# A change to a kernel

A Trainium2 kernel in raw Bass. Each change is traced through the code before it is run; then its result is given, and at the end why.

## The inputs

From the reference program:

~~~python
D_MODEL = 1024
BATCH = 1
SEQ = 512
DEPTH = 2
GRID_W = 64
CTX_LEN = 256
N_MIXERS = 2
N_GLA_LAYERS = (DEPTH + 1) // 2
N_MLA_LAYERS = DEPTH // 2
EPS = 1e-6
GLA_HEADS = 4
GLA_DK = D_MODEL // 2 // GLA_HEADS
GLA_DV = D_MODEL // GLA_HEADS
GLA_GATE_RANK = 16
GLA_GATE_NORMALIZER = 16.0
GLA_CHUNK = 64
GLA_IN = 2 * GLA_HEADS * GLA_DK + 2 * GLA_HEADS * GLA_DV
MLA_HEADS = 8
MLA_NOPE = 128
MLA_ROPE = 64
MLA_QK = MLA_NOPE + MLA_ROPE
MLA_V = 128
MLA_Q_RANK = 384
MLA_KV_RANK = 256
MLA_DOWN = MLA_Q_RANK + MLA_KV_RANK + MLA_ROPE
ROPE_THETA = 10000.0
ROPE_FREQS = MLA_ROPE // 4
Q_BLOCK = 128
D_FF = 2816
CONV_W = 3
HEAD_DIM = 64
SWA_Q_HEADS = 8
SWA_KV_HEADS = 2
WINDOW = 128
BLOCK = 128
DIFF_HEADS = 4
DIFF_QK_DIM = 64
DIFF_V_DIM = 2 * DIFF_QK_DIM
D_FF_2 = ((8 * D_MODEL // 3 + 127) // 128) * 128
CONV_WIDTH = 3
NEG = -1e30
SWA_Q = SWA_Q_HEADS * HEAD_DIM
SWA_KV = SWA_KV_HEADS * HEAD_DIM
DIFF_Q = DIFF_HEADS * 2 * DIFF_QK_DIM
DIFF_V = DIFF_HEADS * DIFF_V_DIM
def setup_inputs(seed=0):
    out = dict(first_inputs(seed))
    for name, value in second_inputs(seed + 1).items():
        if name != "x":
            out[name + "_2"] = value
    return out
def setup_inputs(seed=0):
    import zlib
    import numpy as np
    out = dict(_drawn_inputs(seed))
    spreads = {}
    factors = {'gla_gate_b': 4.126,
     'gla_out_norm': 4.358,
     'mla_q_lora_norm': 8.0,
     'mla_kv_lora_norm': 3.168,
     'mla_q_norm': 8.0,
     'mla_k_norm': 8.0,
     'ffn_conv_b': 3.029,
     'qn_a_2': 8.0,
     'kn_a_2': 8.0,
     'sink_2': 8.0,
     'qn_b_2': 5.516,
     'kn_b_2': 5.922,
     'lk2_2': 4.175,
     'subln_2': 3.916,
     'g_ffn_2': 3.25,
     'conv_b_2': 4.673}
    for name, (base, spread) in spreads.items():
        noise = np.random.default_rng([zlib.crc32(name.encode()), seed]).standard_normal(out[name].shape)
        drawn = base * np.exp(spread * noise) if base else spread * noise
        out[name] = __import__('jax').numpy.asarray(drawn.astype(out[name].dtype))
    for name, factor in factors.items():
        out[name] = (out[name] * factor).astype(out[name].dtype)
    return out
~~~

## The kernel

This version passes the check below. Parts that the changes do not touch are left out, as marked.

~~~python
from contextlib import ExitStack
import numpy as np
import concourse.bass as bass
from concourse import mybir
F32 = mybir.dt.float32
F32R = mybir.dt.float32r
I32 = mybir.dt.int32
ALU = mybir.AluOpType
ACT = mybir.ActivationFunctionType
AX = mybir.AxisListType
P = 128
D = 1024
# ... lines 13 to 15 left out
SEG_X, SEG_C = (0, NX), (NX, NT)
ALL, ONLY_X = (SEG_X, SEG_C), (SEG_X,)
# ... lines 18 to 84 left out
        self.sems, self.n, self.passed = sems, {k: 0 for k in sems}, []
    def at(self, name, lag=0, on=None):
        v = self.n[name] - lag
        return (self.sems[on or name], v) if v > 0 else None
    def next(self, name, by=1):
        self.n[name] += by
        return self.at(name)
# ... lines 92 to 202 left out
def mla_specs(QN0, QR0, MK0, MV0):
# ... lines 204 to 207 left out
    s += [dict(kind="norm", latent="kv", k=2, dmas=1, segs=ALL, half=False, dim=P, gain="kn_nope",
# ... lines 209 to 221 left out
def build(nc, A, out):
    ctx = ExitStack()
    with ctx:
# ... lines 225 to 229 left out
        T = as_loaded.enter_context(nc.sbuf_tensor("temps", [P, 6, NT], F32))
# ... lines 231 to 238 left out
        WL = sb("w_lo", [P, RING], F32R)
# ... lines 240 to 280 left out
        PS = ctx.enter_context(nc.psum_tensor("psum", [P, 8, 512], F32))
# ... lines 282 to 289 left out
        def pieces(segs):
# ... lines 291 to 294 left out
            return ((0, HALF), (HALF, HALF)) if segs is ALL else ((0, NX),)
        def width(segs):
            return NT if segs is ALL else NX
        def lin_at(t, segs, slots, upper=0):
            if segs in (SHIFTED, SHIFTED_X) and slots == 4:
                return raw_tile(ALL if segs is SHIFTED else ONLY_X, t - FFN_T[segs is SHIFTED_X])
            if segs is SHIFTED or segs is SHIFTED_X:
                a = t % slots * 1024 + (128 if segs is SHIFTED else 256)
                return PSF[:, a:a + segs[0][1]]
            if segs is ALL:
                return pair((t + upper + (2 if FFN_T[0] <= t < FFN_T[0] + 60 else 0)) % slots)
            if slots == 4:
                return PS[:, upper + (t - FFN_T[1] + 3) % 4, :]
            return PS[:, (2 * t - upper - FFN_T[1] + 3) % 4, :] if upper else PS[:, 2 * (t % 2), :]
# ... lines 309 to 353 left out
        UP_ROWS = {ALL: raw_rows(lambda k, lo: RAW_WIDE(8 * lo + k), NX, NT, 48, 1),
# ... lines 355 to 361 left out
        def raw_sum(segs):
            return pair(2) if segs is ALL else PS[:, 7, :]
        def raw_tile(segs, j):
            if segs is ALL:
# ... lines 366 to 372 left out
        def up_at(t, segs):
            return lin_at(t, segs, 4, 4 if segs is ONLY_X and t < FFN_T[1] + 60 else 0)
# ... lines 375 to 381 left out
        QA0, KA0, VA0, QB0, KB0, VB0, PT2, E2 = 8192, 10240, 10752, 11264, 13312, 15360, 17408, 19456
        names = """setup_dma x_in0 x_in1 x_in2 x_in3 x_in4 x_in5 x_in6 x_in7 pc_dma w_in0 w_in1 w_in2 w_in3 w_in4 w_in5 ada_in0 ada_in1 ada_in2 ada_in3 ada_in4 ada_in5 ada_in6 ada_in7 rows_in rows_silu block_in0 block_in1 block_in2 block_in3 late_in0 late_in1 out_dma w2_dma
            vt_in ready act_own dve_own w_hi w_lo lin_done free_a free_v
            tr_done cs_made ada_done ada_turned rows_made mod_made res_sq sq_added sum_done rs_made t_made h_hi h_done
            vt_done z_shared z_done z_taken l_made b_made exps_made ends_made ks_made lk_made qk_made q2_made kt_done kt_made sc_done mt_made
            state_done upd o_done o_taken sq_made on_made ot_done ot_taken gated u_made silu_made prod_made act_hi act_ready
            tail_sum tail_rs tail_made rot_in0 rot_in1 kpe_in rope_made down_taken key_taken v_done v_even v_odd up_taken lat_sq lat_sum kpe_squared cn_done kpe_made
            pool_own qk_split tail_hi tail_lo nm_made e_made p_made tp_done pt_made pv_done factor_made y_scaled y_hi y_done od_made
            lam_in lam_sum lam_exp sub_rs zero_made raw_hi raw_done raw_scaled dve_gate""".split()
        sems = {n: ctx.enter_context(nc.semaphore(n)) for n in names}
        def conv_col(kind, l, tap, part, half, i):
            if kind == 1:
                return v_("conv_w", l * 132 + tap * 44 + part * FT + half * FH + i)
            return v_("conv_w2", l * 66 + tap * FT + half * FH + i)
        def bias_col(kind, l, part, half, i):
            if kind == 1:
                return v_("conv_b", l * 44 + part * FT + half * FH + i)
            return v_("conv_b2", l * 22 + half * FH + i)
        GLA_ORDER = [[4, 5, 0, 1, 2, 3], [5, 4, 3, 2, 1, 0]]
        def gla_tile(h, j):
            return AF[:, W0 + (h % 2 * 8 + j) * NT:W0 + (h % 2 * 8 + j + 1) * NT]
        def gate_sums(h, d):
            return gla_tile(h, 4 + d) if h else T[:, 4 + d, :]
        def key_gates(h, d):
            return gla_tile(h, 2 + d) if h else T[:, 2 + d, :]
        def log_gate(h, d):
            if h == 0:
                return key_gates(0, d)
            if h == 1:
                return (ADA_IN[:, 0:NT], SQSUM[:, :])[d]
            return f_(QK0 + (h - 2 + 4 * d) * NT, NT)
        def keys(h, d):
            return key_gates(h, d)
        def queries(h, d):
            return gla_tile(h, d) if h else gate_sums(h, d)
        def decay(h, kind):
            return DEC[:, h % 2, kind * 2 * NCH:(kind + 1) * 2 * NCH].rearrange("p (d c) -> p d c", d=2)
        def tile_decay(h):
            return DEC[:, h % 2, 6 * NCH:7 * NCH].rearrange("p (d t) -> p d t", d=2)
        def gla_value_bank(u, r):
            return PS[:, ((4, 5, 6, 7, 2, 3), (0, 1, 4, 5, 6, 7))[u][r], :]
        def r_tile(h, v):
            return R0 + (2 * h + v) * NT
        def y_tile(h, v):
            return QK0 + (h + 4 * v) * NT
        def ffn_sum(t):
            return pair((t + (2 if t == FFN_T[0] else 0)) % 4)
        def work(d):
            return PSF[:, 2560 + d * NT:2560 + (d + 1) * NT]
        def turned(h, v):
            return PSF[:, v * NT:(v + 1) * NT] if h == GH - 1 else work(v)
        def normed_piece(t):
            return T[:, 4 + t // 3, t % 3 * 256:t % 3 * 256 + 256]
        def mixed(h):
            return AF[:, W0 + (h % 2 * 8 + 6) * NT:W0 + (h % 2 * 8 + 8) * NT].rearrange("p (a n) -> p a n", a=2)[:, :, NT // 2:NT]
        GATED = [T[:, 2, :], ADA_IN[:, 0:NT]]
        STATE = [T[:, 3, 0:512], SQSUM[:, 0:512]]
        LATENTS = ((3, NX, LC0, 384, CNQ0), (2, NT, LC0 + 3 * NX, 256, CN0), (1, NT, LC0 + 3 * NX + 2 * NT, 64, None))
        E1 = [T[:, 2 + n, :] for n in range(4)]
        KV_ROOT, KPE_ROOT, KPE_SQ = (f_(a, NT) for a in (6144, 9216, 8448))
        KV_BUFS = [X[:, 3 * t:3 * t + 3, NX:NT] for t in range(2)]
        def thirds(ap):
            return ap.rearrange("p (a b) -> p a b", a=3)
# ... lines 445 to 450 stand in the diff
            return PS[:, (2, 3, 0, 1)[i % 4], :]
        def value_ready(i):
            return (sems["lin_done"], V_T + 1 + i // 6) if i % 6 == 5 else (sems["v_done"], i + int(i < 5))
        def value_rows(i):
            return f_(MV0 + i % 6 * D + i // 6 * NX, NX)
        def down_latent(m):
            return f_(LC0 + (m * NX if m < 3 else 3 * NX + (m - 3) * NT), NX if m < 3 else NT)
        def down_shift(m):
            return ST[:, 48 + 2 * m:50 + 2 * m]
        MLA_ROPES, ROPES, ROPE_LAG = 5, 13, 4
        MLA_TAILS = 20
        KPE_TURNED = f_(8448, NX)
        ROTATED = [ADA_IN[:, 0:NX], ADA_IN[:, NX:2 * NX]]
        KPE_HIGH = XR[:, 0:3, NX:NT]
        def key_high(h):
            return high_r((6144, 8192)[h // 2 % 2] + h % 2 * NT, NT)
        def query_high(h):
            return high_r((2048, 3072)[h // 2 % 2] + h % 2 * NX, NX)
        def rope_high(g):
            return high_r((7680, 9728)[g % 2], NX)
        PT1 = [AF[:, PT0 + i * NT:PT0 + (i + 1) * NT] for i in range(4)]
        PTB = AF[:, PT2:PT2 + 2048].rearrange("p (t q) -> p t q", q=NX)
        BAND = 9
        def band_bank(n):
            return 4 + 2 * (n % 2)
        def square_high(n):
            return TR[:, 2 * (n % 2):2 * (n % 2) + 2, NX:NT]
        def square_low(n):
            return TR[:, n % 2, 0:NX]
        SCALED_AFTER = 12
        NORMED = X[:, 2:4, NX:NT]
        FACTOR = [f_(E2 + q * 1024 + NX, NX) for q in (0, 3)]
        def one_over_sums(q):
            return f_(E2 + (1 + q // 2) * 1024 + 6 * P + q % 2 * P, P)
        def band_step(n):
            return 2 * (n - BAND) if BAND <= n < 18 else None
        def window(q):
            return max(0, q - 1), min(3, q + 1) - max(0, q - 1) + 1
        block = ctx.enter_context(nc.Block())
        const, weights = A["const"], A["weights"]
        NFIX = [C_FIX + i * PC for i in range(4)]
        @block.sync
        def _(sp):
            C = Counts(sems)
            def load(t):
                if FREED[t] > 0:
                    sp.wait_ge(sems["lin_done"], FREED[t])
                src = weights[START[t]:START[t + 1]].rearrange("(p n) -> p n", p=P)
                sp.dma_start(raw(t), src).then_inc(*C.out(f"w_in{t % N_IN}", 16))
            sp.dma_start(VT[:, :], A["vectors"]).then_inc(*C.out("vt_in", 16))
            xt = A["xt"].rearrange("p (k n) -> p k n", n=NT)
            for k in range(DT):
                sp.dma_start(X[:, k, :], xt[:, k, :]).then_inc(*C.out(f"x_in{k}", 16))
            def load_ada(k):
                sp.dma_start(ada_weights(k), A["ada_first"][k]).then_inc(*C.out(f"ada_in{k}", 16))
            def load_block(b):
                if b >= 4:
                    sp.wait_ge(sems["mod_made"], FIRST + b - 3)
                sp.dma_start(ada_block(b), A["ada"][b]).then_inc(*C.out(f"block_in{b % 4}", 16))
            load_ada(0)
            load(0)
            load_ada(1)
            load(1)
            load(2)
# ... lines 515 to 557 left out
            pool.wait_ge(sems["lin_done"], FFN_T[0] + 2)
# ... lines 559 to 577 left out
                    pool.wait_ge(sems["lin_done"], V_T + 2)
# ... lines 579 to 599 left out
        def _(pe):
# ... lines 601 to 604 left out
            def linear(n, segs, hi, lo, free, slots, ready=None, between=None, upper=0, inside=None, freed=None):
                tiles = range(C.n["lin_done"], C.n["lin_done"] + n)
                for t in tiles:
                    if inside is None:
                        pe.wait_ge(sems["w_lo"], t + 1)
                    wait(pe, C.at(free, lag=slots - 1) if freed is None else freed or None)
                    C.n[free] += 1
                n_k = ROWS[tiles[0]]
                for k in range(n_k):
# ... lines 614 to 616 left out
                    for t in tiles:
                        if inside is not None and k == 0:
                            pe.wait_ge(sems["w_lo"], t + 1)
                        for a, (w, x) in enumerate(((w_hi(t), hi), (w_hi(t), lo), (w_lo(t), hi))):
                            for s, m in pieces(segs):
                                last = mm(lin_at(t, segs, slots, upper)[:, s:s + m], w[:, c], x(k, s, m),
# ... lines 623 to 633 left out
            def norm_sum(segs, at=None):
                dst = at if at is not None else ffn_sum(C.n["lin_done"]) if segs is ALL else PS[:, 4, :]
# ... lines 636 to 660 left out
            def first_sum():
                for k in (0, 1, 2, 7, 3):
# ... lines 663 to 666 left out
                    for s, n in pieces(ALL):
# ... lines 668 to 679 left out
            linear(3, ALL, hi, lo, "free_a", 4, progress("h_done", 8), inside=ahead_of)
            def values_tile(u, c):
                t = C.n["lin_done"]
                pe.wait_ge(sems["w_lo"], t + 1)
                for r in range(NTT):
                    if c == 0:
                        if u == 0 and r == 4:
                            pe.wait_ge(*C.at("free_a", lag=1))
                        if u == 1 and r == 0:
                            pe.wait_ge(*C.at("free_a"))
# ... lines 690 to 712 left out
            for m in range(2, 24):
# ... lines 714 to 718 left out
                linear(1, ALL, hi, lo, "free_a", 2)
# ... lines 720 to 726 left out
            pe.wait_ge(*C.at("free_a"))
# ... lines 728 to 747 left out
                def at(d, t):
                    return PS[:, d, t * P:(t + 1) * P] if t < 4 else PS[:, 2, d * 256 + (t - 4) * P:d * 256 + (t - 3) * P]
# ... lines 750 to 812 left out
            residual(ALL, lambda k, a, n: r_(y_tile(k // 2, k % 2) + a, n), lambda k, a, n: r_(r_tile(k // 2, k % 2) + a, n),
# ... lines 814 to 816 left out
            def ffn(segs, raw=False):
                nt = width(segs)
                hi, lo = (raw_hi, raw_lo) if raw else (wide_of(0), wide_of(1)) if segs is ALL else (hi_of(nt), lo_of(nt))
# ... lines 820 to 824 left out
                else:
                    shifted, rows = SHIFTED if segs is ALL else SHIFTED_X, UP_ROWS[segs]
# ... lines 827 to 832 left out
                    for n, count in enumerate((0, 1, 2, 3) if segs is ALL else (0, 0, 3, 3)):
                        freed = (sems["up_taken"], base + count) if count else ()
                        linear(1, segs, hi, lo, "free_v", 4, progress("h_done", 8) if n == 0 else None, upper=upper, freed=freed)
                for half in range(2):
                    for m in range((1 if raw else FIRST_RAW + 4) * (half == 0), 2 * FH):
                        linear(1, segs, hi, lo, "free_v", 4, upper=upper)
                    residual(segs, a_hi, a_lo, progress("act_ready", FH))
            ffn(ALL)
            class Tail:
                def __init__(self):
                    self.n = 0
                def stage2(self, spec, behind):
                    par = self.n % 2
                    self.n += 1
                    pe.wait_ge(*C.at("free_a", lag=behind))
                    wait(pe, C.at("tail_sum", lag=1, on="tail_made"))
                    dst = flat(2 + par)
                    if spec["kind"] == "norm":
                        if spec["segs"] is ALL:
                            dst = pair(2 + par)
                        for s, n in pieces(spec["segs"]):
                            last = mm(dst[:, s:s + n], blk if spec["half"] else ones, T[:, par, s:s + n], start=True, stop=True)
                    else:
                        for t in range(width(spec["segs"]) // P):
                            last = pe.transpose(dst[:, t * P:(t + 1) * P], T[:, par, t * P:(t + 1) * P], ident)
                    last.then_inc(*C.out("tail_sum"))
            def pipeline(specs, lin, beside):
                tail = Tail()
                for n in range(len(specs) + 1):
                    if n < len(specs):
                        lin(n, specs[n])
                    else:
                        beside()
                    if n >= 1:
                        tail.stage2(specs[n - 1], int(n < len(specs)))
            wide_hi, wide_lo = raw_of(DOWN_ROWS, 0), raw_of(DOWN_ROWS, 1)
            pe.wait_ge(*C.at("free_v", lag=1))
            linear(1, SHIFTED_X, wide_hi, wide_lo, "down_taken", 2, progress("raw_done", 8),
                   between=lambda k: norm_sum(ALL, pair(2)) if k == 6 else None)
            def latent_sum(m):
                if m == 2:
                    pe.wait_ge(*C.next("kpe_squared"))
                    pe.wait_ge(sems["rs_made"], ROOTS_AHEAD + 1)
                else:
                    pe.wait_ge(*C.next("lat_sum"))
                segs = ONLY_X if m == 0 else ALL
                dst = PS[:, 4, :] if m == 0 else pair(2)
                src = KPE_SQ if m == 2 else SQSUM
                for s, n in pieces(segs):
                    last = mm(dst[:, s:s + n], blk if m == 2 else ones, src[:, s:s + n], start=True, stop=True)
                last.then_inc(*C.out("sum_done"))
            for m in range(1, 6):
                linear(1, SHIFTED_X if m < 3 else SHIFTED, wide_hi, wide_lo, "down_taken", 2)
                if m == 3:
                    latent_sum(0)
            C.n["free_a"] += 6
            latent_sum(1)
            specs = mla_specs(QN0, QR0, MK0, MV0)
            def lin(n, s):
                if n == 0:
                    pe.wait_ge(*C.next("cn_done", 3))
                if n == 12:
                    pe.wait_ge(*C.next("cn_done", 2))
                if s["latent"] == "q":
# ... lines 897 to 902 stand in the diff
                if n == 1:
                    pe.wait_ge(sems["rs_made"], ROOTS_AHEAD + 2)
            def value_row(i):
# ... lines 906 to 911 stand in the diff
                    pe.wait_ge(sems["v_odd" if i % 2 else "v_even"], i // 2 - 1)
                a = CN0 + i % 6 * P
                for k in range(2):
                    w = slice(k * NX, (k + 1) * NX)
                    rows_hi, rows_lo = r_(a + k * NT, P), r_(a + 1536 + k * NT, P)
                    mm(value_bank(i), rows_hi, w_hi(t)[:, w], start=(k == 0), stop=False)
                    mm(value_bank(i), rows_lo, w_hi(t)[:, w], start=False, stop=False)
                    last = mm(value_bank(i), rows_hi, w_lo(t)[:, w], start=False, stop=(k == 1))
                last.then_inc(*C.out("lin_done" if i % 6 == 5 else "v_done"))
            def first_values():
                value_row(0)
                value_row(1)
            pipeline(specs, lin, first_values)
            VM = AF[:, MV0:MV0 + 6 * D].rearrange("p (t v) -> p t v", v=D)
            first = C.n["nm_made"]
            def block_of(n):
                return 2 * (n // 8) + n % 2, n // 2 % 4
            def plain(n):
                h, q = block_of(n)
                if n % 8 == 0:
                    pe.wait_ge(sems["qk_split"], 6 + 5 * (h // 2))
                if n >= 2:
                    pe.wait_ge(sems["e_made"], n - 1)
                q_hi, q_lo = query_high(h)[:, q * P:(q + 1) * P], head_r(QN0 + h * NX + q * P, P)
                for a, m in ((0, NX), (NX, NC_)):
                    dst, k_hi, k_lo = flat(2 + n % 2)[:, a:a + m], key_high(h)[:, a:a + m], head_r(MK0 + h * NT + a, m)
                    mm(dst, q_hi, k_hi, start=True, stop=False)
                    mm(dst, q_hi, k_lo, start=False, stop=False)
                    mm(dst, q_lo, k_hi, start=False, stop=False)
            def rotated(p):
                h, q = block_of(2 * p)
                q_hi, q_lo = rope_high(h // 2)[:, q * P:(q + 1) * P], head_r(QR0 + h // 2 * NX + q * P, P)
                for a, m in ((0, NX), (NX, NC_)):
                    k_hi, k_lo = KPE_HIGH[:, a // NC_:(a + m) // NC_, :], thirds(head_r(KPE0, NT))[:, a // NC_:(a + m) // NC_, :]
                    for j, (x, w) in enumerate(((q_hi, k_hi), (q_hi, k_lo), (q_lo, k_hi))):
                        for n in (2 * p, 2 * p + 1):
                            rows = slice(64 * (n % 2), 64 * (n % 2) + 64)
                            last = mm(flat(2 + n % 2)[:, a:a + m].rearrange("p (a b) -> p a b", b=NC_), x[rows], w[rows],
                                      start=False, stop=j == 2)
                last.then_inc(*C.out("sc_done"))
            def turn(n):
                pe.wait_ge(sems["p_made"], n + 1)
                if n:
                    pe.wait_ge(sems["pt_made"], n)
                for t in range(6):
                    last = pe.transpose(flat(0)[:, t * P:(t + 1) * P], E1[n % 4][:, t * P:(t + 1) * P], ident)
                last.then_inc(*C.out("tp_done"))
            def values(n):
                h, q = block_of(n)
                pe.wait_ge(sems["pt_made"], n + 1)
                if q == 0 and h >= 2:
                    pe.wait_ge(sems["y_done"], h - 1)
                for t in range(6):
                    last = mm(PS[:, 2 + h % 2, q * P:(q + 1) * P], VM[:, t, h * P:(h + 1) * P], PT1[n % 4][:, t * P:(t + 1) * P],
                              start=(t == 0), stop=(t == 5))
                if q == 3:
                    last.then_inc(*C.out("pv_done"))
            for i in range(2, 6):
                value_row(i)
            pe.wait_ge(*C.at("tail_sum", on="tail_made"))
            pe.wait_ge(sems["rope_made"], MLA_ROPES)
            plain(0)
            plain(1)
            rotated(0)
# ... lines 976 to 999 left out
            for l in range(2):
# ... lines 1001 to 1004 left out
                first, t0 = C.n["free_a"], C.n["lin_done"]
# ... lines 1006 to 1009 left out
                        pe.wait_ge(sems["tail_rs"], normed + sum(s["kind"] == "norm" for s in specs[:n + 1]))
                    else:
                        pe.wait_ge(sems["tail_made"], tails + n + 1)
                def tail(n):
# ... lines 1014 to 1019 left out
                    else:
                        pe.wait_ge(sems["free_a"], first + n + 1)
# ... lines 1022 to 1087 left out
                    def at(k):
                        if n == 0 and k == 3:
                            sums()
                        if p is not None:
                            if k == 1:
                                scores(p)
                                scores(p + 1)
                                values(p - 2)
                                values(p - 1)
                            if k == 4:
                                turn(p)
                        if n == 17 and k == 3:
                            wide_scores(0)
                        if n and k == (6 if p is None else 5):
                            tail(n - 1)
                        if n == 17 and k == 6:
                            wide_scores(1)
                        if p is not None and k == 7:
                            turn(p + 1)
                    return at
                ready = progress("raw_done", 8)
                for n in range(18):
                    linear(1, ONLY_X, raw_hi, raw_lo, "free_a", 2, ready if n == 0 else None, between(n), t0)
# ... lines 1111 to 1169 left out
        def _(act):
            C = Counts(sems)
            eps = CF[:, C_LAM + 5:C_LAM + 6]
            def step(out_, in_, func, signal, after=None, **kw):
                wait(act, after or C.before_last())
                act.activation(out_, in_, func, **kw).then_inc(*C.out(signal))
# ... lines 1176 to 1192 left out
            def norm(segs, shift, dim=D, splits=((2, 2),)):
                t, nt = C.n["lin_done"], width(segs)
                act.wait_ge(*C.next("sum_done"))
                inverse_root(T[:, 2, 0:nt], ffn_sum(t) if segs is ALL else PS[:, 4, :], dim, "rs_made")
# ... lines 1197 to 1207 left out
            def up_norm(segs, shift):
# ... lines 1209 to 1213 left out
                for k in range(DT):
                    act.wait_ge(*C.next("t_made"))
                    for s in segs:
                        to = wide_of(0)(k, s[0], seg_n(s)) if segs is ALL else hi_of(NX)(k, s[0], seg_n(s))
# ... lines 1218 to 1251 left out
            def square(m, x, nt, added, ready):
# ... lines 1253 to 1255 left out
                step(T[:, 4 + m % 2, 0:nt] if m else SQSUM[:, 0:nt], x, ACT.Square, "res_sq")
            def ffn_up(kind, l, half, segs):
                nt = width(segs)
                for i in range(FH):
                    raw = kind == 2
                    for part in range(2):
# ... lines 1262 to 1266 left out
                        if kind == 1 or part == 0:
# ... lines 1268 to 1270 left out
                            elif half == 0 and 2 * i + part < FIRST_RAW:
                                src = raw_taken_to(segs, 2 * i + part)
                                act.wait_ge(*C.next("up_taken"))
                                if i == part == 0:
                                    act.wait_ge(sems["h_done"], (3 if segs is ALL else 4) * DT)
# ... lines 1276 to 1305 left out
            for k in range(DT):
                act.wait_ge(*C.next(f"x_in{k}", 16))
                step(FIRST_SQ[k], X[:, k, :], ACT.Square, "res_sq")
# ... lines 1309 to 1315 left out
            norm(ALL, mod_shift(0, 0), splits=((-1, 1), (0, 2), (5, 3)))
# ... lines 1317 to 1342 left out
            for m in range(25):
# ... lines 1344 to 1350 left out
                src = lin_at(t, ALL, 4 if m < 3 else 2)
                if m == 17:
                    act.wait_ge(sems["mod_made"], FIRST + MIX_BLOCKS)
                if m == 0:
                    step(f_(Z1_0, NT), src, ACT.Identity, "free_a", bias=v_("gate_one"))
                elif m <= 8:
                    step(f_(QK0 + (m - 1) * NT, NT), src, ACT.Copy, "free_a")
                else:
                    step(f_(R0 + (m - 17) * NT, NT), src, ACT.Silu, "free_a")
# ... lines 1360 to 1377 left out
                act.wait_ge(*C.next("kt_done"))
                for d in range(2):
                    step(gla_tile(h, 4 + d), work(d), ACT.Copy, "kt_made")
            def high(h):
                for v in range(2):
                    act.wait_ge(*C.next("gated"))
                    step(r_(y_tile(h, v), NT), GATED[v], ACT.Copy, "h_hi")
            def taken(h):
                act.wait_ge(*C.next("o_done"))
                for n in range(2):
                    step(T[:, 4 + n, :], PSF[:, n * NT:(n + 1) * NT], ACT.Copy, "o_taken")
            def squared_out():
                for t in range(NTT):
                    scrap = (SQSUM, T[:, 3])[t % 2][:, 512:768]
                    step(scrap, normed_piece(t), ACT.Square, "sq_made", after=C.at("o_taken") if t == 0 else None,
                         accum_out=ST[:, t:t + 1])
            def normed():
                step(ST[:, 8:8 + NTT], ST[:, 0:NTT], ACT.Ln, "act_own", after=C.at("sq_made"), scale=1.0 / 256, bias=eps)
                step(ST[:, 8:8 + NTT], ST[:, 8:8 + NTT], ACT.Exp, "act_own", after=C.at("act_own"), scale=-0.5)
                for t in range(NTT):
                    step(normed_piece(t), normed_piece(t), ACT.Identity, "on_made", after=C.at("act_own") if t == 0 else None,
                         scale=ST[:, 8 + t:9 + t])
            def turned_out(h, v):
                if v == 0:
                    act.wait_ge(*C.next("ot_done"))
                    act.wait_ge(sems["h_done"], DT + 2 * h)
                step(GATED[v], work(v), ACT.Identity, "ot_taken", scale=v_("gla_norm", v))
            keys_turned(0)
            for h in range(GH):
                early = h + 2 < GH
                if early:
                    key_exponential(h + 1, 0)
                    query_exponential(h + 1, 0)
                    key_exponential(h + 1, 1)
                    softplus(h + 2)
                if h:
                    normed()
                if h + 1 < GH and not early:
                    key_exponential(h + 1, 0)
                    query_exponential(h + 1, 0)
                if h:
                    turned_out(h - 1, 0)
                if h + 1 < GH and not early:
                    key_exponential(h + 1, 1)
                if h + 1 < GH:
                    chunk_ends(h + 1)
                if h:
                    turned_out(h - 1, 1)
                if h + 1 < GH:
                    query_exponential(h + 1, 1)
                taken(h)
                if h + 1 < GH:
                    keys_turned(h + 1)
                if h:
                    high(h - 1)
                squared_out()
            normed()
            high(GH - 1)
            residual(ALL, True, UP_ROWS[ALL])
            ffn(1, 0, ALL, mod_shift(0, 1), gain=DOWN_ROWS)
            def pipeline(specs, slots, latents):
                for n in range(len(specs) + 1):
                    latents(n)
                    if n < len(specs):
# ... lines 1442 to 1449 stand in the diff
                            src = lin_at(t, ONLY_X, slots)
                            step(T[:, par, 0:NX], src, ACT.Square, "act_own")
                            step(T[:, 2 + par, 0:NX], src, ACT.Copy, "free_a")
                    if n >= 1:
                        par, sp_ = (n - 1) % 2, specs[n - 1]
                        C.n["tail_sum"] += 1
                        if sp_["kind"] == "norm":
                            act.wait_ge(*C.at("tail_sum"))
                            nt = width(sp_["segs"])
                            src = pair(2 + par) if sp_["segs"] is ALL else PS[:, 4 + 2 * par, :]
                            inverse_root(T[:, 4 + par, 0:nt], src, sp_["dim"], "tail_rs")
            load_set(LN_EXP_SET)
            act.wait_ge(*C.next("sum_done"))
            inverse_root(DOWN_RS, thirds(pair(2)), D, "rs_made")
            def squares(m):
                n_t, nt, base, _, _ = LATENTS[m]
                wait(act, C.at("free_a"))
                for t in range(n_t):
                    step(KPE_SQ if m == 2 else T[:, t, 0:nt], f_(base + t * nt, nt), ACT.Square, "kpe_squared" if m == 2 else "lat_sq")
            def latent_root(m):
                act.wait_ge(*C.next("sum_done"))
                inverse_root((T[:, 4, 0:NX], KV_ROOT, KPE_ROOT)[m], PS[:, 4, :] if m == 0 else pair(2), LATENTS[m][3], "rs_made")
            def latent_high(m):
                n_t, nt, _, _, dst = LATENTS[m]
                for t in range(n_t):
                    act.wait_ge(*C.next("t_made"))
                    if m:
                        step(thirds(r_(dst + t * nt, nt)), KV_BUFS[t], ACT.Copy, "h_hi")
                    else:
                        step(r_(dst + t * nt, nt), T[:, 3 if t % 2 == 0 else 5, 0:nt], ACT.Copy, "h_hi")
            def latents(n):
                if n == 0:
                    latent_root(1)
                if n == 1:
                    latent_root(2)
                if n == 2:
                    latent_high(1)
                if n == 20:
                    ahead()
                    value_row(0)
            def value_row(i):
                act.wait_ge(*value_ready(i))
                step(value_rows(i), value_bank(i), ACT.Copy, "v_even")
            for m in range(6):
                ahead()
                act.wait_ge(*C.next("down_taken"))
                segs = ONLY_X if m < 3 else ALL
                for s in segs:
                    part = down_latent(m)[:, s[0]:s[1]]
                    step(part, part, ACT.Identity, "free_a" if s is segs[-1] else "act_own",
                         bias=down_shift(m)[:, 1:2] if s is SEG_C else down_shift(m)[:, 0:1])
                if m == 2:
                    squares(0)
                if m == 3:
                    latent_root(0)
                    latent_high(0)
                if m == 4:
                    squares(1)
            squares(2)
            pipeline(mla_specs(QN0, QR0, MK0, MV0), 2, latents)
            SC = float(192) ** -0.5
            def exps(n):
                b = n % 2
                act.wait_ge(*C.next("nm_made"))
# ... lines 1514 to 1541 left out
            for l in range(2):
# ... lines 1543 to 1547 left out
                def squared(n):
# ... lines 1549 to 1551 left out
                    step(T[:, n % 2, 0:NX], T[:, 2 + n % 2, 0:NX], ACT.Square if specs[n]["kind"] == "norm" else ACT.Copy, "free_a")
                    if specs[n]["kind"] == "norm":
                        step(square_high(n), halves(T[:, n % 2, 0:NX]), ACT.Copy, "tail_hi", after=C.at("free_a"))
# ... lines 1555 to 1626 left out
                def taken(j):
                    act.wait_ge(*C.next("pv_done"))
                    if j == 3:
                        step(T[:, 1, 0:NX], PS[:, 2, :], ACT.Square, "od_made")
                    step(T[:, 0, 0:NX], PS[:, 2, :], ACT.Copy, "act_own")
                    if j < 3:
                        step(T[:, 1, 0:NX], PS[:, 2, :], ACT.Square, "od_made")
# ... lines 1634 to 1658 left out
        def _(dve):
            C = Counts(sems)
            def step(op, signal, *args, after=None, **kw):
                wait(dve, after or C.before_last())
                op(*args, **kw).then_inc(*C.out(signal))
# ... lines 1664 to 1674 left out
            def up_norm(segs, gain, shift):
# ... lines 1676 to 1685 left out
                    dve.wait_ge(sems["lin_done"], t + j + 1)
# ... lines 1687 to 1689 left out
                for k in range(DT):
# ... lines 1691 to 1693 left out
                    for s in segs:
                        hi, lo = [wide_of(n)(k, s[0], seg_n(s)) if segs is ALL else (hi_of, lo_of)[n](NX)(k, s[0], seg_n(s)) for n in range(2)]
# ... lines 1696 to 1730 left out
            def residual(segs, gate, squares, upper=0, rows=None):
                nt = width(segs)
                for m in range(8):
# ... lines 1734 to 1741 left out
                    for s in segs:
                        x = X[:, m, s[0]:s[1]]
                        step(stt, "free_v" if s is segs[-1] else "dve_own", x, lin_at(t, segs, 4, upper)[:, s[0]:s[1]], gate(m, s), x,
# ... lines 1745 to 1768 left out
            def ffn_up(kind, l, half, segs):
                nt = width(segs)
                for i in range(FH):
                    raw = kind == 2
                    for part in range(2):
# ... lines 1774 to 1779 left out
                        if raw and part == 0:
                            dve.wait_ge(*C.at("lin_done"))
                            src = SCALED[i % 2]
                            step(tt, "raw_scaled", halves(src), halves(lin_at(t, segs, 4)), RS, ALU.mult)
# ... lines 1784 to 1791 left out
                    else:
                        step(tt, "free_v", T[:, 3, 0:nt], lin_at(t, segs, 4), T[:, 2, 0:nt], ALU.mult)
# ... lines 1794 to 1798 left out
            def ffn(kind, l, segs, gain, shift, gate, last=False, next_gain=None):
# ... lines 1800 to 1803 left out
                for half in range(2):
                    ffn_up(kind, l, half, segs)
                    if half == 1 and segs is ALL:
# ... lines 1807 to 1847 left out
            def first_scaled(k):
                for s in ALL:
                    step(stt, "t_made" if s is SEG_C else "dve_own", T[:, (0, 1, 3)[k % 3], s[0]:s[1]], X[:, k, s[0]:s[1]],
                         gain(k, s), T[:, 2, s[0]:s[1]], ALU.mult, ALU.mult)
            def first_low(k):
                dve.wait_ge(*C.next("h_hi"))
                for s in ALL:
# ... lines 1855 to 1970 left out
                step(tt, "h_done", r_(r_tile(h, v), NT), GATED[v], r_(y_tile(h, v), NT).bitcast(F32), ALU.subtract)
            decayed_key(0, 0)
            decayed_key(0, 1)
            far_decays(0)
            dve.wait_ge(*C.next("exps_made", 2))
            for d in range(2):
                decayed_queries(0, d)
            dve.wait_ge(sems["lin_done"], 25)
            scaled_keys(0)
            for d in range(2):
                lifted_keys(0, d)
            ahead()
            gains(0, 1)
            for h in range(GH):
                ahead_of = h + 1 < GH
                if h >= 2:
                    gated(h - 2, (1,))
                masked(h, h >= 2)
                update(h, 0)
                update(h, 1)
                late = h == GH - 2
                if late:
                    running_sum(h + 1, 0)
                elif ahead_of:
                    log_gates(h + 2)
                update(h, 2)
                if late:
                    running_sum(h + 1, 1)
                elif ahead_of:
                    decayed_key(h + 1, 0)
                update(h, 3)
                if ahead_of:
                    decayed_key(h + 1, 0 if late else 1)
                if h and ahead_of:
                    gated(h - 1, (0,))
                update(h, 4)
                if late:
                    decayed_key(h + 1, 1)
                if ahead_of:
                    decayed(h + 1)
                else:
                    gated(h - 1)
                    for v in range(2):
                        low(h - 1, v)
            gated(GH - 1)
            for v in range(2):
                low(GH - 1, v)
            residual(ALL, mod_col(0, 16), True, 1, UP_ROWS[ALL])
            ffn(1, 0, ALL, mod_gain(0, 1), mod_col(0, 24), mod_col(0, 40), next_gain=DOWN_ROWS)
            def rotate(dst, key=False):
                r = (C.n["rope_made"] - 1) % 2
                dve.wait_ge(*C.next("kpe_in" if key else f"rot_in{r}", 32))
                step(tt, "dve_own", SQSUM[:, 0:NX], KPE_TURNED if key else ROTATED[r], CP[:, PC_SIN:PC_SIN + NX], ALU.mult)
                step(tt, "dve_own", dst, dst, CP[:, PC_COS:PC_COS + NX], ALU.mult)
                step(tt, "rope_made", dst, dst, SQSUM[:, 0:NX], ALU.add, after=C.at("dve_own"))
            def pipeline(specs, latents):
                def tail(n):
                    s_ = specs[n]
                    nt = width(s_["segs"])
                    C.n["tail_sum"] += 1
                    dve.wait_ge(*C.next("tail_rs"))
                    step(stt, "tail_made", head_f(s_["dst"], nt), key_buffer(n) if n >= FIRST_KEY else T[:, 2 + n % 2, 0:nt], v_(s_["gain"]),
                         T[:, 4 + n % 2, 0:nt], ALU.mult, ALU.mult)
                for n in range(len(specs) + 1):
# ... lines 2035 to 2041 stand in the diff
                        ahead()
                    if 1 <= n <= FIRST_KEY:
                        tail(n - 1)
                    if n >= FIRST_KEY + 2:
                        tail(n - 2)
                    if n == len(specs):
                        tail(n - 1)
                    if n >= ROPE_LAG and specs[n - ROPE_LAG].get("rope") is not None:
                        rotate(head_f(specs[n - ROPE_LAG]["rope"], NX))
            dve.wait_ge(*C.next("rs_made"))
            def taken(m):
                t = C.n["lin_done"] - 1
                src = lin_at(t, SHIFTED_X if m < 3 else SHIFTED, 2)
                dve.wait_ge(*C.at("lin_done"))
                step(cp, "dve_own", down_shift(m), src[:, NX:NX + 2])
                to = down_latent(m)
                step(tt, "down_taken" if m < 3 else "dve_own", halves(to[:, 0:NX]), halves(src[:, 0:NX]), DOWN_RS[:, 0:2], ALU.mult)
                if m >= 3:
                    step(tt, "down_taken", to[:, NX:NT], src[:, NX + 2:WIDE], DOWN_RS[:, 2], ALU.mult)
            def latent_sum(m):
                nt, n_t = NX if m == 0 else NT, 3 - m
                dve.wait_ge(*C.next("lat_sq", n_t))
                for t in range(1, n_t):
                    step(tt, "lat_sum" if t == n_t - 1 else "dve_own", SQSUM[:, 0:nt],
                         T[:, 0, 0:nt] if t == 1 else SQSUM[:, 0:nt], T[:, t, 0:nt], ALU.add, after=None if t == 1 else C.at("dve_own"))
            def latent(m):
                n_t, nt, base, _, dst = LATENTS[m]
                dve.wait_ge(*C.next("rs_made"))
                for t in range(n_t):
                    buf = T[:, 3 if t % 2 == 0 else 5, 0:nt]
                    step(stt, "t_made", buf, f_(base + t * nt, nt), v_("q_lora", t), T[:, 4, 0:nt], ALU.mult, ALU.mult)
                    dve.wait_ge(*C.next("h_hi"))
                    a = dst + t * nt
                    step(tt, "cn_done", r_(a + 1536, nt), buf, r_(a, nt).bitcast(F32), ALU.subtract)
            def latents(n):
                _, nt, base, _, dst = LATENTS[1]
                if n == 0:
                    dve.wait_ge(*C.next("rs_made"))
                    for t in range(2):
                        step(stt, "t_made", KV_BUFS[t], thirds(f_(base + t * nt, nt)), v_("kv_lora", t), thirds(KV_ROOT), ALU.mult, ALU.mult)
                if n == 1:
                    dve.wait_ge(*C.next("rs_made"))
                    step(stt, "kpe_made", head_f(KPE0, nt), f_(LATENTS[2][2], nt), v_("kn_rope"), KPE_ROOT, ALU.mult, ALU.mult)
                if n == 2:
                    for t in range(2):
                        dve.wait_ge(*C.next("h_hi"))
                        a = dst + t * nt
                        step(tt, "cn_done", thirds(r_(a + 1536, nt)), KV_BUFS[t], thirds(r_(a, nt).bitcast(F32)), ALU.subtract)
                if n == ROPE_LAG:
                    dve.wait_ge(*C.next("pc_dma", 16))
                    rotate(head_f(KPE0, NX), True)
                if n == 20:
                    ahead()
                    value_row(1)
            def value_row(i):
                dve.wait_ge(*value_ready(i))
                step(cp, "v_odd", value_rows(i), value_bank(i))
            for m in range(6):
                ahead()
                taken(m)
                if m == 2:
                    latent_sum(0)
                if m == 3:
# ... lines 2105 to 2153 left out
            for l in range(2):
# ... lines 2155 to 2196 left out
                def scaled(n):
                    dve.wait_ge(sems["lin_done"], t0 + n + 1)
                    step(tt, "raw_scaled", halves(T[:, 2 + n % 2, 0:NX]), halves(lin_at(t0 + n, ONLY_X, 2, t0)), RS, ALU.mult,
# ... lines 2200 to 2262 left out
                for n in range(16):
# ... lines 2264 to 2269 left out
                    else:
                        dve.wait_ge(*C.at("lin_done"))
                        x = X[:, n // 2, 0:NX]
                        step(tt, "free_v", x, lin_at(t, ONLY_X, 2, t0), x, ALU.add)
# ... lines 2274 to 2300 left out
~~~

## The check

Each version is built for the chip and then run in the instruction-level simulator with its race detector on. The run must end, and the outputs must be finite and agree with the reference within bounds. A version can fail by a data race, a semaphore race, a deadlock, NaN or inf, wrong values, a read of memory that it has not written, or a refusal by the build. The simulator fills memory that was never written with NaN and refuses most reads of bytes that still belong to an earlier tile. The race detector takes semaphore waits and drains, with what follows from them, as order. Queue order serves between TensorE's matmuls and transposes, except in the row-tile case below; on another engine it does not order a compute instruction's write after an earlier compute instruction's read, whatever the distance. It also counts as data races, when nothing orders them, two engines on one PSUM bank and 32-partition quadrant, reads included; two matmuls from different row tiles of one tiling mode into one bank and quadrant; and two Pool instructions in which different Q7 cores both read or both write the same 16 partitions, the cores being counted from each operand's start partition. A wait on an engine's compute instruction covers its earlier compute instructions. Most reads of SBUF or PSUM bytes last written under another tensor's name are refused, padding included.

## Change 1, to the kernel above

~~~diff
--- before.py
+++ after.py
@@ -445,6 +445,7 @@
         ROOTS_AHEAD, GLA_SCORES = 4, 3 * GH
         DOWN_RS = X[:, 0:3, NX:NT]
         FIRST_KEY, LAST_KEY = 12, 19
+        FREED_AHEAD = 17 + 6
         def key_buffer(n):
             return (T[:, 2, :], T[:, 3, :], SQSUM[:, :])[n % 3]
         def value_bank(i):
@@ -897,6 +898,8 @@
                     h2, l2 = (lambda k, a, m: r_(CNQ0 + k * NX + a, m)), (lambda k, a, m: r_(CNQ0 + 1536 + k * NX + a, m))
                 else:
                     h2, l2 = (lambda k, a, m: r_(CN0 + k * NT + a, m)), (lambda k, a, m: r_(CN0 + 1536 + k * NT + a, m))
+                if n >= FIRST_KEY + 2:
+                    pe.wait_ge(*C.next("key_taken"))
                 linear(1, s["segs"], h2, l2, "free_a", 2)
                 if n == 0:
                     latent_sum(2)
@@ -906,6 +909,8 @@
                 t = C.n["lin_done"]
                 if i % 6 == 0:
                     pe.wait_ge(sems["w_lo"], t + 1)
+                if i in (0, 2):
+                    pe.wait_ge(*C.next("key_taken"))
                 if i < 4:
                     pe.wait_ge(*C.at("free_a", lag=int(i < 2)))
                 else:
@@ -1442,8 +1447,8 @@
                         par, sp_ = n % 2, specs[n]
                         t = ahead()
                         if n >= FIRST_KEY:
-                            act.wait_ge(*C.next("key_taken"))
-                            step(T[:, par, :], key_buffer(n), ACT.Square, "free_a")
+                            act.wait_ge(*C.at("lin_done"))
+                            step(T[:, par, :], lin_at(t, ALL, slots), ACT.Square, "free_a")
                         else:
                             act.wait_ge(*C.at("lin_done"))
                             wait(act, C.at("tail_sum", on="tail_made"))
@@ -2035,7 +2040,7 @@
                     latents(n)
                     if FIRST_KEY <= n <= LAST_KEY:
                         t = C.n["lin_done"]
-                        dve.wait_ge(sems["lin_done"], t + 1)
+                        dve.wait_ge(sems["free_a"], FREED_AHEAD + n + 1)
                         dve.wait_ge(sems["tail_made"], n - 1 if n < FIRST_KEY + 2 else n - 2)
                         step(cp, "key_taken", key_buffer(n), lin_at(t, ALL, 2), after=C.at("rope_made") if n == FIRST_KEY + 2 else None)
                     if n < len(specs):
~~~

### Trace

1. The hunks in order.
 - New constant `FREED_AHEAD = 17 + 6` (23).
 - PE `lin`: from `n >= FIRST_KEY + 2` (14) a wait on the next `key_taken`.
 - PE `value_row`: the same for `i in (0, 2)`.
 - ACT key branch: waits `lin_done` and squares the PSUM pair into `T[:, par, :]`, no longer `key_buffer(n)`.
 - DVE key copy: waits `free_a` at `FREED_AHEAD + n + 1` instead of `lin_done`.

2. Is 23 the real `free_a` count when the pipeline starts? ACT's loop `for m in range(25)` writes `R0 + (m - 17) * NT` in its last branch, so m = 9 to 16 must be the value tiles. That leaves 9 + 8 = 17 signals. PE has `linear(3, ...)` and then 22 trips, of which 8 are value tiles: 3 + 14 = 17. The FFN and residual use `free_v`. The six down tiles signal `free_a` once each (`if s is segs[-1]`), and PE adds `C.n["free_a"] += 6`. Pipeline step n signals one, so step n ends at 24 + n. The lines that skip the value tiles are left out; the printed indices give 17. DVE's target 24 + n is exactly ACT's square of tile n.

3. ACT and DVE now both read one PSUM pair. The Trainium skill's PSUM page counts two engines reading one bank and quadrant as a collision. For n = 12, DVE waits for `free_a` 36, signalled by ACT's square of tile 12; for n = 19 it waits for 43. The copy follows the finished square. ACT's square follows `lin_done` for its own tile. The reads are apart in time.

4. Can PE refill the pair before DVE has copied it? With two slots, lin(n) waits `free_a` 23 + n - 1, the square of tile n - 2. That no longer implies the copy; `key_taken` does. At n = 14 it is 1 (copy of 12), at n = 16 it is 3 (copy of 14), at n = 19 it is 6 (copy of 17). lin(12) and lin(13) reuse tiles 10 and 11, which only ACT reads.

5. The value rows use banks 2, 3, 0, 1. Rows 0 and 1 wait `free_a` with lag 1, so banks 2 and 3 belonged to tile 18. Row 0 waits `key_taken` 7, the copy of 18; row 1 follows on the same queue. Row 2 waits 8, the copy of 19, before banks 0 and 1. Six waits plus two equals the eight copies of 12 to 19.

6. What went with ACT's old `key_taken` wait? It carried DVE's `tail_made` wait into ACT. ACT writes `T[:, 4 + par]` for spec n - 1, which DVE's tail(n - 3) read. ACT now waits `tail_sum`; PE's stage2(n - 1) waits `tail_made` at n - 2, which includes tail(n - 3). At n = 15 this is `tail_made` 13, tail(12). It closes transitively. For `T[:, par]`, the reader was stage2(n - 2), and ACT waited for its `tail_sum` in trip n - 1.

7. Are the key buffers still safe? `key_buffer(15)` is `T[:, 2, :]`, last read by tail(12); the copy waits `tail_made` 13. `key_buffer(12)` follows `tail_made` 11, after tail(10). ACT's former read of the buffer is gone, and ACT's own writes to `T[:, 2 + par]` end at n = 11, with `free_a` waited on later. Each tail reads the buffer under the DVE copy's own signals as before.

8. Does the new chain close on itself? At n = 14, lin(14) needs copy 12, which needs square 12 and `tail_made` 11 (DVE trip 11). Square 14 needs lin(14). Copy 14 needs square 14 and `tail_made` 12, issued in DVE trip 12. stage2(13) needs square 13 and tail(11). tail(12) comes after copy 14 and needs root(12), made in ACT trip 13. Nothing waits forward.

9. The end: PE trip 20 runs row 0 (copy 18) and row 1, then stage2(19), needing `tail_made` 18, tail(17) of DVE trip 19. DVE's `value_row(1)` waits `v_done` 2, already attainable. ACT's row 0 precedes root(19). No cycle.

10. The operands are legal: ScalarE reads fp32 PSUM and writes fp32 SBUF, 768 wide, as the DVE copy read the same pair. The values squared are the same bits as before.

11. The riskiest access is lin(n) overwriting a pair DVE still copies; `pe.wait_ge(*C.next("key_taken"))` closes it with counts 1 to 6, then 7 and 8. The remaining doubt is the count of 17, which rests partly on unseen lines. The forecast is a pass.

Verdict before the run: it passes the check (chance of passing: 88 in 100).

### Result

The version passed the check. It also gave the right result on a Trainium2 chip.

## Why change 1 passed

A near version failed with a data race:

~~~text
PsumBankConflict: PSUM bank conflict (core 0): DVE READ(psum) and the earlier Activation READ(psum) both use PSUM bank 2, partitions 0-31, and nothing orders them: the earlier instruction is Activation instruction #576 and engine DVE is only synchronized with Activation instructions through #574.
Prior Instruction I-17919 : ACT Activation wait:S[tail_rs]>=11 out=[dt.float32@temps_set:[[4608, 128], [1, 768]]] in=[dt.float32@psum_set+1152:[[4096, 128], [1, 768]], 0, 1, 0] func=ActivationFunctionType.Square  update:S[free_a]++1
[cut]
~~~

From that version to this one:

~~~diff
--- before.py
+++ after.py
@@ -446,4 +446,5 @@
         DOWN_RS = X[:, 0:3, NX:NT]
         FIRST_KEY, LAST_KEY = 12, 19
+        FREED_AHEAD = 17 + 6
         def key_buffer(n):
             return (T[:, 2, :], T[:, 3, :], SQSUM[:, :])[n % 3]
@@ -2040,5 +2041,5 @@
                     if FIRST_KEY <= n <= LAST_KEY:
                         t = C.n["lin_done"]
-                        dve.wait_ge(sems["lin_done"], t + 1)
+                        dve.wait_ge(sems["free_a"], FREED_AHEAD + n + 1)
                         dve.wait_ge(sems["tail_made"], n - 1 if n < FIRST_KEY + 2 else n - 2)
                         step(cp, "key_taken", key_buffer(n), lin_at(t, ALL, 2), after=C.at("rope_made") if n == FIRST_KEY + 2 else None)
~~~

The change makes ScalarE square the key tile straight from PSUM: `step(T[:, par, :], lin_at(t, ALL, slots), ACT.Square, "free_a")`. VectorE still copies the same pair with `step(cp, "key_taken", ...)`. Two engines must not be in one PSUM bank and quadrant together, reads included. The check, the message and the Trainium skill's PSUM page all say so.

What holds is `dve.wait_ge(sems["free_a"], FREED_AHEAD + n + 1)`. ACT has signalled `free_a` 17 + 6 = 23 times before the pipeline, then once per step, so 24 + n is exactly the square of tile n: 36 for n = 12 and 43 for n = 19.

The near version waited `sems["lin_done"], t + 1`, which orders the copy after the matmul only. Its message shows that: a Square from PSUM, signalling `free_a`, against a DVE read in bank 2, with DVE synchronized only through #574 and not #576. The output starts at column 0 of `temps` and the wait is `tail_rs` 11, so the Square is likely that of n = 12. The message does not name the DVE instruction; likely it is the key copy.

The trace in hindsight. The forecast was right. Step 3 decided it, with the count from step 2: both reads of the pair are ordered by `free_a` 24 + n, which is what the near version lacks. Step 2 rested partly on left-out lines for the count 17; the pass settles that doubt, which step 11 left open. Step 11 ranked the PE refill as riskiest, while the near version failed at the double read that step 3 closed. The refill waits recount as stated: six for n = 14 to 19, plus two in `value_row`, eight in all. Their removal was not run.

To carry over. When a change makes a second engine read a PSUM tile directly, check that a wait orders the two readers against each other as well as after the matmul, and recount any hand-written semaphore offset up to that point.
